# A change to a kernel

A Trainium2 kernel in raw Bass. Each change is traced through the code before it is run; then its result is given, and at the end why.

## The inputs

From the reference program:

~~~python
D_MODEL = 2048
BATCH = 1
SEQ = 256
DEPTH = 1
CHUNK = 64
Q_BLOCK = 128
PLE_DIM = 256
FOX_HEADS = 8
FOX_HEAD_DIM = D_MODEL // 16
GLA_HEADS = 4
GLA_KEY_DIM = D_MODEL // 16
GLA_VAL_DIM = D_MODEL // 8
GLA_GATE_RANK = 16
GLA_GATE_TAU = 16.0
D_FF = ((8 * D_MODEL // 3 + 255) // 256) * 256
EPS = 1e-6
FOX_W = FOX_HEADS * FOX_HEAD_DIM
GLA_KW = GLA_HEADS * GLA_KEY_DIM
GLA_VW = GLA_HEADS * GLA_VAL_DIM
IN_SPLITS = (FOX_W, FOX_W, FOX_W, FOX_HEADS, GLA_KW, GLA_KW, GLA_VW, GLA_VW, GLA_GATE_RANK)
D_IN = sum(IN_SPLITS)
kernel_name = "hybrid_fox_gla_macaron_ple"
_drawn_inputs = setup_inputs
def setup_inputs(seed: int = 0) -> dict:
    key = jax.random.key(seed)
    ks = iter(jax.random.split(key, 32))
    f32 = jnp.float32
    def w(shape, fan_in):
        return jax.random.normal(next(ks), (DEPTH,) + shape, f32) * (fan_in ** -0.5)
    def gain(shape):
        return 1.0 + 0.05 * jax.random.normal(next(ks), shape, f32)
    def bias(shape, mean=0.0, std=0.01):
        return mean + std * jax.random.normal(next(ks), shape, f32)
    return {
        "x": jax.random.normal(next(ks), (BATCH, SEQ, D_MODEL), f32),
        "p": jax.random.normal(next(ks), (DEPTH, BATCH, SEQ, PLE_DIM), f32),
        "ffn1_norm": gain((DEPTH, D_MODEL)),
        "ffn1_w_gate": w((D_MODEL, D_FF), D_MODEL),
        "ffn1_w_up": w((D_MODEL, D_FF), D_MODEL),
        "ffn1_w_down": w((D_FF, D_MODEL), D_FF),
        "mix_norm": gain((DEPTH, D_MODEL)),
        "w_in": w((D_MODEL, D_IN), D_MODEL),
        "fox_forget_bias": bias((DEPTH, FOX_HEADS), mean=3.0, std=0.1),
        "gla_gate_up": w((GLA_GATE_RANK, GLA_KW), GLA_GATE_RANK),
        "gla_gate_bias": bias((DEPTH, GLA_KW)),
        "gla_head_norm": gain((DEPTH, GLA_VAL_DIM)),
        "w_branch_fox": w((FOX_W, D_MODEL), FOX_W),
        "w_branch_gla": w((GLA_VW, D_MODEL), GLA_VW),
        "w_merge_gate": w((D_MODEL, 2 * D_MODEL), D_MODEL),
        "b_merge_gate": bias((DEPTH, 2 * D_MODEL)),
        "w_out": w((D_MODEL, D_MODEL), D_MODEL),
        "ffn2_norm": gain((DEPTH, D_MODEL)),
        "ffn2_w_gate": w((D_MODEL, D_FF), D_MODEL),
        "ffn2_w_up": w((D_MODEL, D_FF), D_MODEL),
        "ffn2_w_down": w((D_FF, D_MODEL), D_FF),
        "ple_norm": gain((DEPTH, D_MODEL)),
        "w_ple_proj": w((PLE_DIM, D_MODEL), PLE_DIM),
        "w_ple_gate": w((D_MODEL, D_MODEL), D_MODEL),
        "final_norm": gain((D_MODEL,)),
    }
def setup_inputs(seed=0):
    import zlib
    import numpy as np
    out = dict(_drawn_inputs(seed))
    spreads = {}
    factors = {'fox_forget_bias': 43.144,
     'gla_gate_bias': 8.0,
     'gla_head_norm': 4.05,
     'b_merge_gate': 8.0,
     'ffn2_norm': 3.282,
     'ple_norm': 143.998}
    for name, (base, spread) in spreads.items():
        noise = np.random.default_rng([zlib.crc32(name.encode()), seed]).standard_normal(out[name].shape)
        drawn = base * np.exp(spread * noise) if base else spread * noise
        out[name] = __import__('jax').numpy.asarray(drawn.astype(out[name].dtype))
    for name, factor in factors.items():
        out[name] = (out[name] * factor).astype(out[name].dtype)
    return out
~~~

## The kernel

This version passes the check below. Parts that the changes do not touch are left out, as marked.

~~~python
from collections import namedtuple
from contextlib import ExitStack
import numpy as np
import concourse.bass as bass
from concourse import mybir
P = 128
F32 = mybir.dt.float32
F32R = mybir.dt.float32r
ALU = mybir.AluOpType
ACT = mybir.ActivationFunctionType
AX_X = mybir.AxisListType.X
TOK = 256
# ... lines 13 to 22 left out
DV = 256
RANK = 16
TAU = 16.0
CHUNK = 64
EPS = 1e-6
COLS = 512
BK = 2
RING = 4
NEG = -3.0e38
FQ, FK, FV, GQ, GK, GV, GR = 0, 8, 16, 24, 28, 32, 40
SLABS = 48
FLOG = 3 * HEADS * DH
GLA0 = FLOG + HEADS
GDOWN = GLA0 + 2 * GH * DK + 2 * GH * DV
THIN = HEADS + RANK
THIN_FOX = 32
# ... lines 39 to 45 stand in the diff
FULL = 2
MIX = 4
NEXT_OF = {"ffn1": "project", "ffn2": "ple"}
FIRST = {"ffn1": 1, "ffn2": 0}
Pair = namedtuple("Pair", "kind part n units kt0")
def ffn_pairs():
    pairs, j = [], 0
    for part, ups in enumerate(PARTS):
        kt0 = 4 * sum(PARTS[:part])
        pairs += [Pair("up", part, j + n, UNITS, 4 * n) for n in range(ups)]
        pairs += [Pair("down", part, n, 2 * ups, kt0) for n in range(2)]
        j += ups
    return pairs
FFN = ffn_pairs()
LAST_DOWN = len(FFN) - 1
LAST_UP = [i for i in range(LAST_DOWN) if FFN[i].kind == "up" and FFN[i + 1].kind == "down"]
PAIR = {"ffn1": FFN + [Pair("mix", None, n, UNITS, 0) for n in range(MIX)], "ffn2": FFN}
# ... lines 63 to 69 stand in the diff
def stage_of(ffn, i):
    b, a = shared_units(ffn, i), shared_units(ffn, i + 1)
    plain = [("S", i, u) for u in range(b, PAIR[ffn][i].units)]
    own = []
    for u in range(b):
        own.append(("B", i, u))
        if len(plain) > 2:
            own.append(plain.pop(0))
    own += plain
    if a:
        own = [*own[:-1], *[("A", i + 1, u) for u in range(a)], own[-1]]
    return own
def ffn_items(ffn):
    return sum(len(stage_of(ffn, i)) for i in range(FIRST[ffn], len(PAIR[ffn])))
def sum_made_at(i):
    return 4 if FFN[i].part == len(PARTS) - 1 else 2
def steps_early(name, stage, k):
    pair = PAIR[name][stage[0].pair]
    return pair.kind == "down" and pair.units == 6 and stage[k].kind == "A" and stage[k].unit == 0
# ... lines 89 to 92 left out
PHASES = {
    "ffn1": (2 * len(PAIR["ffn1"]), None), "project": (12 - 2 * MIX, 8), "merge": (8, 8), "branch": (8, 4), "out": (4, 8),
    "ffn2": (2 * len(PAIR["ffn2"]), None), "ple": (4, 9),
}
PLE_GROUPS = (("E", 0, 0, "acc0"), ("E", 1, 1, "fox"), ("G", 0, 2, "acc2"), ("E", 2, 10, "fox"),
# ... lines 98 to 105 left out
    turn, t = {}, 0
    for name, n in TURNS.items():
        turn[name] = t
        t += n
    return block, group, turn, b
SKIP_STAGES = (2, 8, 13, 11)
def ring_order(stage_of_item, size, first):
    count = len(stage_of_item)
    skips = (size - 1 - first - (count - 1)) % size
    skip_at = [stage_of_item.index(i) for i in SKIP_STAGES[:skips]]
    assert len(skip_at) == skips
    order, at = [], first
    for n in range(count):
        if n in skip_at:
            at += 1
        order.append(at % size)
# ... lines 122 to 135 stand in the diff
            stage = []
            for kind, pair, u in stage_of(name, i):
                q = quads[at - b0]
                raw, r_free, r_split, r_count, trio, t_free, t_count, step = None, 0, 0, 0, None, 0, 0, 0
                if kind != "B":
                    raw = slots[slot]
                    slot += 1
                    counts["raw"][raw] += 1
                    r_free, r_split, r_count = raw_free[raw], raw_split[raw], counts["raw"][raw]
                    raw_free[raw], raw_split[raw] = at + 1, 0
# ... lines 146 to 152 stand in the diff
                    t_free, t_count, step = trio_free[trio], counts["trio"][trio], steps
                if kind == "B":
                    trio = trio_of[pair, u]
                    trio_free[trio] = at + 1
                stage.append(Item(kind, pair, u, at, q, quad_free[q], raw, r_free, r_split, r_count, trio, t_free, t_count, step))
                quad_free[q] = at + 1
                at += 1
            made.append(stage)
        stages[name] = made
        split_after = [max(quad_free[n], raw_free[2 + n]) for n in range(2)]
        after[block[NEXT_OF[name]]] = (raw_free[0:2], split_after)
    return stages, after
def build(nc, x, x_turned, all_gains, p, ffn1_up, ffn1_w_down, w_in,
          fox_forget_bias, gla_gate_up, gla_gate_bias, w_branch_fox, w_branch_gla,
          w_merge_gate, b_merge_gate, w_out, ffn2_up, ffn2_w_down,
          w_ple_proj, w_ple_gate, final_norm, cum_rows, out):
# ... lines 169 to 172 left out
        for name, later in NEXT_OF.items():
            if blk >= BLOCK[later]:
                n -= padded(ffn_items(name))
        return n // RING + 1
    def split_after(blk):
        first = blk - blk % RING
        return AFTER[first][1][blk % RING // 2] if first in AFTER else blk - RING + 1
    ADDED = {}
    for name, first in FIRST.items():
        for i in range(first, len(PAIR[name])):
            if shared_units(name, i):
                ADDED[name, i] = len(ADDED) + 1
    ROWS = {"down1": GROUP["ffn1"] + 2 * (LAST_DOWN - 1), "out": GROUP["out"], "down2": GROUP["ffn2"] + 2 * (LAST_DOWN - 1)}
    UP_TURN = {"ffn1": TURN["up1"], "ffn2": TURN["up2"]}
    def item_counts(name, it):
        end = BLOCK[NEXT_OF[name]]
# ... lines 189 to 200 stand in the diff
        def sb(name, shape, dt=F32):
            return ctx.enter_context(nc.sbuf_tensor(name, shape, dt))
        def shared(*views):
            size, made = 0, []
            for name, shape, dt in views:
                with nc.sbuf_tensor(name, shape, dt) as made_one:
                    made.append(made_one)
                n = 4
                for s in shape[1:]:
                    n *= s
                size = max(size, n)
            sb(views[0][0] + "_room", [P, size // 4])
            return made
        def sem(name):
            return ctx.enter_context(nc.semaphore(name))
        h = sb("h", [P, TT, D])
        x_both, more2, more2_r, ple_room = shared(("x_both", [P, 2 * KD, TOK], F32R), ("more2", [P, 16, COLS], F32),
                                        ("more2_r", [P, 16, COLS], F32R), ("ple_room", [P, 8, TT, COLS], F32))
        x_hi, x_lo = x_both[:, 0:KD, :], x_both[:, KD:, :]
        slab_r, slab = shared(("slab_r", [P, SLABS, TOK], F32R), ("slab", [P, SLABS, TT, P], F32))
# ... lines 221 to 226 stand in the diff
        w_hi = sb("w_hi", [P, RING, BK, COLS], F32R)
        scratch = sb("scratch", [P, TT, COLS])
        ident = sb("ident", [P, P])
        causal, up_to = corner[:, 0:3 * P], corner[:, 3 * P:4 * P]
        later_in_chunk, ones, thin_rows = corner[:, 4 * P:5 * P], corner[:, 5 * P:6 * P], corner[:, 6 * P:8 * P]
        in_chunk = sb("in_chunk", [P, 2])
        gains = sb("gains", [P, 4 * KD + 2])
        minus_half = sb("minus_half", [P, 2])
        sumsq = sb("sumsq", [P, TT, 4])
        meansq = sb("meansq", [P, TT])
        rstd = sb("rstd", [P, TT])
        room_flat = room[:, :, :].rearrange("p a c -> p (a c)")
        def in_room(first, size):
            return room_flat[:, first:first + size]
        merge_bias = in_room(0, 2 * COLS).rearrange("p (a c) -> p a c", a=2)
# ... lines 242 to 252 left out
        decay = sb("decay", [P, GH * 4])
        gla_sumsq, gla_meansq, gla_rstd = sb("gla_sumsq", [P, 2]), sb("gla_meansq", [P, 2]), sb("gla_rstd", [P, 2])
        def tiles_in(ring):
            return ring[:, :, :, :].rearrange("p r b c -> p (r b) c")
        def more(name):
            return (more1, more1_r) if name == "ffn1" else (more2, more2_r)
        def hi_quad(name, q):
            return tiles_in(w_hi)[:, 4 * q:4 * q + 4, :] if q < 2 else more(name)[1][:, 4 * q - 4:4 * q, :]
        def tall(name, q, split):
            if q < 2:
                return tiles_in((raw, raw_r)[split])[:, 4 * q:4 * q + 4, :]
            if q < 4:
                return tiles_in((lo_raw, w_lo)[split])[:, 4 * q - 8:4 * q - 4, :]
            return more(name)[split][:, 0:4, :]
        def later_tiles(name, trio, split):
            if trio == 0:
# ... lines 269 to 287 stand in the diff
        thin_flat = gates[:, 6, :, :].rearrange("p t c -> p (t c)")
        thin_raw = thin_flat[:, 0:KD * THIN].rearrange("p (k c) -> p k c", k=KD)
        thin_w = y_r[:, 0:8, :].rearrange("p a (b c) -> p (a b) c", c=P)
        gate_up = gates[0:RANK + 1, 5, 0, :]
        down_t = gates[0:32, 5, 1, 0:TOK]
        embedding = ple_room[:, 0:4, :, :]
        final_gain = ple_room[:, 4:6, :, :].rearrange("p g t c -> p (g t c)")
        p_tm = slab[:, 12:14, :, :].rearrange("p a b c -> p (a b c)").rearrange("p (t c) -> p t c", t=TT)
        p_hi, p_lo = slab_r[:, 14:16, :], slab_r[:, 28:30, :]
        acc = [ctx.enter_context(nc.psum_tensor(f"acc{i}", [P, COLS], F32)) for i in range(4)]
        turn_bank = [ctx.enter_context(nc.psum_tensor(f"turn{i}", [P, COLS], F32)) for i in range(2)]
        fox_bank = [ctx.enter_context(nc.psum_tensor(f"fox{i}", [P, COLS], F32)) for i in range(2)]
        x_banks, y_banks = acc, [*turn_bank, *fox_bank]
        def banks_of(name, pair):
# ... lines 302 to 308 stand in the diff
        raw_full = [sem(f"raw_full{i}") for i in range(RING)]
        hi_split = sem("hi_split")
        lo_split = sem("lo_split")
        multiplied = sem("multiplied")
        read_out = sem("read_out")
        turned = sem("turned")
        turned_hi = sem("turned_hi")
        turned_lo = sem("turned_lo")
        x_full = [sem(f"x_full{i}") for i in range(4)]
        x_t_full = [sem(f"x_t_full{i}") for i in range(len(X_CHUNKS))]
        gains_full = sem("gains_full")
        first_raw, first_hi, first_lo = sem("first_raw"), sem("first_hi"), sem("first_lo")
        warm_ready = sem("warm_ready")
        ident_ready, consts = sem("ident_ready"), sem("consts")
        pool_chain = sem("pool_chain")
        silu_done = sem("silu_done")
# ... lines 325 to 354 left out
        def _(sp):
            def slot_free(blk):
                first = blk - blk % RING
                if first in AFTER:
                    sp.wait_ge(multiplied, AFTER[first][0][blk % RING // 2])
                else:
                    sp.wait_ge(lo_split, blk - RING + 1)
            def load(blk, src):
                if blk >= RING:
                    slot_free(blk)
                sp.dma_start(raw[:, blk % RING, :, :], src.rearrange("(k p) c -> p k c", p=P))\
                  .then_inc(raw_full[blk % RING], 32)
            def feed_forward(name, w_up, w_down):
                if name == "ffn1":
                    sp.dma_start(raw[:, 0, 0, :], w_up[0, 0, :, 0, :]).then_inc(first_raw, 16)
                    sp.dma_start(raw[:, 0, 1, :], w_up[0, 0, :, 2, :]).then_inc(raw_full[0], 32)
                    for j in range(1, FIRST_BLOCKS):
                        if j >= RING:
                            slot_free(j)
                        sp.dma_start(raw[:, j % RING, :, :], w_up[0, j // 2, :, j % 2::2, :])\
# ... lines 375 to 379 left out
                        if j % 2 == 0 and 6 <= j < 14:
                            c = (j - 6) // 2
                            columns = slice(COLS * c, COLS * (c + 1))
                            sp.dma_start(h[:, :, columns], x_tm[:, :, columns]).then_inc(x_full[c], 16)
                for stage in STAGES[name]:
                    for it in stage:
                        pair = PAIR[name][it.pair]
# ... lines 387 to 390 left out
                        if it.raw_free > 0:
                            sp.wait_ge(multiplied, it.raw_free)
                        to = tall(name, it.raw, 0)
                        if pair.kind == "up":
                            source = w_up[pair.n, it.unit]
                            first, second = source[:, 0:2, :], source[:, 2:4, :]
                        else:
                            r = (pair.kt0 + BK * it.unit) * P
                            col = 2 * COLS * pair.n + (HEADS if pair.kind == "mix" and 2 * COLS * pair.n >= FLOG else 0)
                            w, columns = w_in if pair.kind == "mix" else w_down, slice(col, col + 2 * COLS)
                            source = w[0, r:r + BK * P, columns].rearrange("(k p) c -> p k c", p=P)
                            first, second = [w[0, r + k * P:r + (k + 1) * P, columns]
# ... lines 403 to 405 left out
                        if it.kind == "S":
                            sp.dma_start(to, source).then_inc(tall_full[it.raw], 16)
                        if it.kind == "A":
                            sp.dma_start(to[:, 0:3:2, :], first).then_inc(tall_full[it.raw], 16)
                            if it.trio_free > 0:
                                sp.wait_ge(multiplied, it.trio_free)
                            sp.dma_start(later_tiles(name, it.trio, 0)[0][:, 0:2, :], second).then_inc(trio_full[it.trio], 16)
            def plain(blk, w, row, col):
                load(blk, w[0, row:row + BK * P, col:col + COLS])
            feed_forward("ffn1", ffn1_up, ffn1_w_down)
            for g in range(2 * MIX, 12):
                for j in range(8):
                    plain(BLOCK["project"] + 8 * (g - 2 * MIX) + j, w_in, BK * P * j, COLS * g + HEADS)
            for g in range(8):
                for j in range(8):
                    plain(BLOCK["merge"] + 8 * g + j, w_merge_gate, BK * P * j, COLS * g)
            for c in range(4):
                for n, w in enumerate((w_branch_fox, w_branch_gla)):
                    for j in range(4):
                        plain(BLOCK["branch"] + 8 * c + 4 * n + j, w, BK * P * j, COLS * c)
            for g in range(4):
                for j in range(8):
                    plain(BLOCK["out"] + 8 * g + j, w_out, BK * P * j, COLS * g)
            feed_forward("ffn2", ffn2_up, ffn2_w_down)
            for kind, c, first, _ in PLE_GROUPS:
                if kind == "E":
                    plain(BLOCK["ple"] + first, w_ple_proj, 0, COLS * c)
                else:
                    for j in range(8):
                        plain(BLOCK["ple"] + first + j, w_ple_gate, BK * P * j, COLS * c)
            def store(t, c):
                columns = slice(COLS * c, COLS * (c + 1))
# ... lines 438 to 447 left out
        def _(pool):
# ... lines 449 to 462 left out
            pool.wait_ge(multiplied, BLOCK["project"])
# ... lines 464 to 488 left out
            def load_bias(g):
                if g >= 2:
                    pool.wait_ge(read_out, GROUP["merge"] + g - 1)
                pool.dma_start(merge_bias[:, g % 2, :],
                               b_merge_gate[0:1, COLS * g:COLS * (g + 1)].to_broadcast([P, COLS]))\
# ... lines 494 to 529 left out
            last_part = next(i for i, pair in enumerate(FFN) if pair.part == len(PARTS) - 1)
            pool.wait_ge(multiplied, STAGES["ffn2"][last_part][0].at)
            pool.dma_start(p_tm, p[0, 0].rearrange("(t p) c -> p t c", p=P)).then_inc(tail_full, 16)
            pool.wait_ge(multiplied, BLOCK["ple"])
# ... lines 534 to 540 left out
        def _(act):
# ... lines 542 to 546 left out
            def split(blk, slot, full):
                act.wait_ge(raw_full[slot], 32 * full)
                if not isinstance(blk, int) or blk >= RING:
                    act.wait_ge(multiplied, split_after(blk) if isinstance(blk, int) else blk - RING + 1)
                nc.scalar.activation(w_hi[:, slot, :, :], raw[:, slot, :, :], ACT.Copy).then_inc(hi_split, 1)
            def splits(blk, j0, j1, full=None):
                for j in range(j0, j1):
                    if full is None:
                        split(blk + j, (blk + j) % RING, filled(blk + j))
                    else:
                        split(blk + j, j % RING, full + j // RING)
# ... lines 558 to 567 left out
            def square_tile(c, t):
                made = nc.scalar.activation(scratch[:, t, :], h[:, t, COLS * c:COLS * (c + 1)], ACT.Square,
# ... lines 570 to 575 left out
            def silu(after, name, pair):
                act.wait_ge(multiplied, after)
# ... lines 578 to 585 left out
            def split_item(name, it):
                if it.kind == "S":
                    act.wait_ge(tall_full[it.raw], 16 * it.raw_count)
                if it.kind == "A":
                    act.wait_ge(steps_made, it.step)
                act.wait_ge(multiplied, it.quad_free)
# ... lines 592 to 596 left out
                last.then_inc(hi_split, item_counts(name, it))
            def copy_parts(name, pair):
                last_shared = [it for it in STAGES[name][pair - 1 - FIRST[name]] if it.kind == "A"][-1]
                act.wait_ge(multiplied, last_shared.at + 1)
# ... lines 601 to 621 left out
            def feed_forward(name, normed, hi, gain, rows=None, p_turn=False):
                for n, stage in enumerate(STAGES[name]):
                    i = FIRST[name] + n
                    for k, it in enumerate(stage):
                        split_item(name, it)
                        if k == 0 and shared_units(name, i):
                            copy_parts(name, i)
                        if k == 0 and i == LAST_DOWN + 1:
                            turn_rows("down" + name[-1], 2, hi, gain)
                        if k == 2 and i == LAST_DOWN + 1:
                            turn_rows("down" + name[-1], 3, hi, gain)
                        if k == 1 and i > 0 and PAIR[name][i - 1].kind == "up":
                            if i == 1:
                                act.wait_ge(rstd_done, normed)
                            silu(stage[0].at, name, i - 1)
                        if k == 1 and i > 0 and PAIR[name][i - 1].kind == "mix":
# ... lines 638 to 644 stand in the diff
                        if i + 1 in LAST_UP and k == sum_made_at(i) + 1:
                            split_sums(name, i + 2, 0)
                        if i + 1 in LAST_UP and k == sum_made_at(i) + 4 and shared_units(name, i + 2) == HS:
                            split_sums(name, i + 2, 1)
                        if i in LAST_UP and k == 3:
                            split_sums(name, i + 1, shared_units(name, i + 1) - 1)
                        if i == LAST_DOWN and k == 3:
                            if p_turn:
                                turn_plain(TURN["p"], TURN["p"] % 2, p_hi)
                            turn_rows("down" + name[-1], 0, hi, gain)
                        if i == LAST_DOWN and k == 5:
                            turn_rows("down" + name[-1], 1, hi, gain)
            def project_out(after, banks, slab0, func=ACT.Copy):
                act.wait_ge(multiplied, after)
                for t in range(TT):
                    last = nc.scalar.activation(slab[:, slab0:slab0 + 4, t, :],
# ... lines 661 to 663 left out
            def mix_out(name, pair, after):
                n = PAIR[name][pair].n
                if n == 0:
                    act.wait_ge(rstd_done, 2)
                for ct in range(2):
                    project_out(after, banks_of(name, pair)[2 * ct:2 * ct + 2], 8 * n + 4 * ct)
# ... lines 670 to 686 left out
            nc.scalar.activation(w_hi[:, 0, 0, :], raw[:, 0, 0, :], ACT.Copy).then_inc(first_hi, 1)
# ... lines 688 to 691 left out
            nc.scalar.activation(w_hi[:, 0, 1, :], raw[:, 0, 1, :], ACT.Copy).then_inc(hi_split, 1)
            x_part(1)
            for j in range(1, FIRST_BLOCKS):
# ... lines 695 to 700 left out
                split(b + j, j % RING, j // RING + 1)
# ... lines 702 to 713 left out
            mix_out("ffn1", LAST_DOWN + MIX, start)
# ... lines 715 to 849 left out
            feed_forward("ffn2", 3, y_r, 3 * KD, rows=lambda: turn_rows("out", 3, y_r, 2 * KD), p_turn=True)
            def ple_gate(c):
                _, _, first, banks = next(x for x in PLE_GROUPS if x[:2] == ("G", c))
                if c > 0:
                    act.wait_ge(gained, TT * c)
                act.wait_ge(multiplied, BLOCK["ple"] + first + 8)
# ... lines 856 to 858 left out
            def ple_embedding(c):
                _, _, first, banks = next(x for x in PLE_GROUPS if x[:2] == ("E", c))
                act.wait_ge(multiplied, BLOCK["ple"] + first + 1)
# ... lines 862 to 864 left out
            def square_last(c):
                act.wait_ge(sumsq_done, 16 + c)
                for t in range(TT):
                    act.wait_ge(gained, 2 * c + t + 1)
                    last = nc.scalar.activation(turn_bank[t][:, :], h[:, t, COLS * c:COLS * (c + 1)], ACT.Square,
# ... lines 870 to 899 left out
            for t in range(TT):
# ... lines 901 to 904 left out
                nc.scalar.activation(turn_bank[t][:, :], h[:, t, 3 * COLS:], ACT.Square, scale=D ** -0.5,
# ... lines 906 to 908 left out
                nc.scalar.activation(h[:, t, 0:COLS], embedding[:, 0, t, :], ACT.Copy, scale=rstd[:, t:t + 1])\
                    .then_inc(out_ready_act, 1)
            act.wait_ge(out_ready_act, TT)
            act.dma_start(out_tm[:, 1, 0:COLS], h[:, 1, 0:COLS]).then_inc(stored, 16)
            act.wait_ge(out_ready_dve, 3 * TT)
            act.dma_start(out_tm[:, 1, COLS:2 * COLS], h[:, 1, COLS:2 * COLS]).then_inc(stored, 16)
        @block.vector
        def _(dve):
# ... lines 917 to 921 left out
            def split(blk, slot):
                dve.wait_ge(hi_split, blk + 1)
                nc.vector.tensor_tensor(w_lo[:, slot, :, :], raw[:, slot, :, :], w_hi[:, slot, :, :].bitcast(F32),
                                        ALU.subtract).then_inc(lo_split, 1)
            def splits(blk, j0, j1, slot0=None):
                for j in range(j0, j1):
                    split(blk + j, (blk + j) % RING if slot0 is None else (slot0 + j) % RING)
# ... lines 929 to 945 left out
            def hidden_out(name, pair):
                banks = banks_of(name, pair)
                for ct in range(2):
                    silus[0] += 1
                    dve.wait_ge(silu_done, silus[0])
                    for t in range(TT):
                        part = scratch[:, t, ct * TOK:(ct + 1) * TOK]
                        last = nc.vector.scalar_tensor_tensor(out=part, in0=banks[2 * ct + t][:, TOK:], scalar=rstd[:, t:t + 1],
                                                              in1=part, op0=ALU.mult, op1=ALU.mult)
# ... lines 955 to 962 left out
            def split_item(name, it):
# ... lines 964 to 969 left out
                last.then_inc(lo_split, item_counts(name, it))
            def make_steps(name, it):
                dve.wait_ge(tall_full[it.raw], 16 * it.raw_count)
                dve.wait_ge(trio_full[it.trio], 16 * it.trio_count)
                q, later = tall(name, it.raw, 0), later_tiles(name, it.trio, 0)
# ... lines 975 to 989 left out
            def make_sums(name, pair, u, hi=None, lo=None):
                if last_added[0] > 0:
                    dve.wait_ge(combined, last_added[0])
                if PAIR[name][pair].kind == "down":
                    first_up = sum(PARTS[:PAIR[name][pair].part])
                    dve.wait_ge(turned_lo, UP_TURN[name] + 2 * first_up + u + 1)
                if PAIR[name][pair].kind != "down" or u >= FULL:
# ... lines 997 to 1014 left out
            def add_rows(c, banks, factor):
                for t in range(TT):
                    rows = h[:, t, COLS * c:COLS * (c + 1)]
# ... lines 1018 to 1020 left out
            def rows_out(c, after, factor):
                dve.wait_ge(multiplied, after)
# ... lines 1023 to 1026 left out
            def feed_forward(name, hi, lo, next_hi, next_lo, gain, first_rows=None, later_rows=None, p_turn=False):
                for n, stage in enumerate(STAGES[name]):
                    i = FIRST[name] + n
                    for k, it in enumerate(stage):
# ... lines 1031 to 1033 left out
                        if k == 0 and n == 0 and first_rows:
                            first_rows()
                        if k == 0 and shared_units(name, i):
                            combine(name, i)
                        if k == 0 and i == LAST_DOWN + 1:
                            dve.wait_ge(multiplied, it.at)
                            add_rows(3, banks_of(name, LAST_DOWN)[2:4], 0.5)
                            turn_rows("down" + name[-1], 2, next_hi, next_lo, gain)
                        if k == 2 and i == LAST_DOWN + 1:
                            turn_rows("down" + name[-1], 3, next_hi, next_lo, gain)
                            mean_square(1)
                        if k == 1 and i > 0 and PAIR[name][i - 1].kind == "up":
                            hidden_out(name, i - 1)
                        if k == 1 and i > 0 and PAIR[name][i - 1].kind == "down" and i <= LAST_DOWN:
                            dve.wait_ge(multiplied, stage[0].at)
                            for ct in range(2):
# ... lines 1050 to 1058 stand in the diff
                        if k == turned_at(stage) and i > 0 and PAIR[name][i - 1].kind == "up":
                            turn_hidden(name, i - 1)
                        if i + 1 in LAST_UP and k == sum_made_at(i):
                            make_sums(name, i + 2, 0)
                        if i + 1 in LAST_UP and k == sum_made_at(i) + 1:
                            split_sums(name, i + 2, 0)
                        if i + 1 in LAST_UP and k == sum_made_at(i) + 3 and shared_units(name, i + 2) == HS:
                            make_sums(name, i + 2, 1)
                        if i in LAST_UP and k == 2:
                            u = shared_units(name, i + 1) - 1
                            make_sums(name, i + 1, u, slab_r[:, 0:HID, :], slab_r[:, HID:2 * HID, :])
                        if i + 1 in LAST_UP and k == sum_made_at(i) + 4 and shared_units(name, i + 2) == HS:
                            split_sums(name, i + 2, 1)
                        if i in LAST_UP and k == 3:
                            split_sums(name, i + 1, shared_units(name, i + 1) - 1)
                        if i == LAST_DOWN and k == 3:
                            if p_turn:
                                turn_plain(TURN["p"], TURN["p"] % 2, p_hi, p_lo)
                            turn_rows("down" + name[-1], 0, next_hi, next_lo, gain)
                        if i == LAST_DOWN and k == 5:
                            turn_rows("down" + name[-1], 1, next_hi, next_lo, gain)
                    if i == LAST_DOWN:
                        dve.wait_ge(half_done, 1 if name == "ffn1" else 2)
                        add_rows(2, banks_of(name, LAST_DOWN)[0:2], 0.5)
# ... lines 1083 to 1088 left out
            nc.vector.tensor_tensor(w_lo[:, 0, 0, :], raw[:, 0, 0, :], w_hi[:, 0, 0, :].bitcast(F32), ALU.subtract)\
# ... lines 1090 to 1093 left out
            nc.vector.tensor_tensor(w_lo[:, 0, 1, :], raw[:, 0, 1, :], w_hi[:, 0, 1, :].bitcast(F32), ALU.subtract)\
# ... lines 1095 to 1097 left out
            for j in range(1, FIRST_BLOCKS):
# ... lines 1099 to 1103 left out
                split(b + j, j % RING)
# ... lines 1105 to 1151 left out
            def merge_out(g, after):
                dve.wait_ge(multiplied, after)
# ... lines 1154 to 1238 left out
            def branch_a_out(c, after):
                dve.wait_ge(multiplied, after)
# ... lines 1241 to 1244 left out
            def branch_b_out(c, after):
                dve.wait_ge(multiplied, after)
# ... lines 1247 to 1296 left out
            feed_forward("ffn2", y_r, y_r[:, KD:, :], y_r, y_r[:, KD:, :], 3 * KD,
                         first_rows=lambda: rows_out(3, BLOCK["ffn2"], 1.0), later_rows=last_turns, p_turn=True)
            def ple_out(c):
                dve.wait_ge(embedded, c + 1)
                columns = slice(COLS * c, COLS * (c + 1))
# ... lines 1302 to 1326 left out
            for t in range(TT):
                rows = h[:, t, 3 * COLS:]
# ... lines 1329 to 1332 left out
                nc.vector.tensor_tensor(embedding[:, 3, t, :], rows, final_gain[:, 3 * COLS:], ALU.mult).then_inc(gained, 1)
# ... lines 1334 to 1336 left out
                for c in (2, 3, 1):
                    nc.vector.tensor_scalar(h[:, t, COLS * c:COLS * (c + 1)], embedding[:, c, t, :], rstd[:, t:t + 1],
                                            None, ALU.mult).then_inc(out_ready_dve, 1)
        @block.tensor
        def _(pe):
            def blocks(blk, bank, hi, lo, j0, j1, nb, slot0=None, tiles=None, banks=None):
                for j in range(j0, j1):
# ... lines 1344 to 1356 left out
                    last.then_inc(multiplied, 1)
# ... lines 1358 to 1387 left out
            def plain_part(name, it, ct, hi, lo, primed):
                banks, whole, rest = banks_of(name, it.pair), hi_quad(name, it.quad), lo_parts(name, it)[0]
                for k in range(BK):
                    for t in range(TT):
                        tok, kt = slice(t * P, (t + 1) * P), BK * it.unit + k
                        last = product(banks[2 * ct + t][:, :], hi(kt)[:, tok], lo(kt)[:, tok], whole[:, 2 * k + ct, :],
                                       rest[:, 2 * k + ct, :], not primed and kt == 0,
                                       not primed and kt == BK * PAIR[name][it.pair].units - 1, primed)
                return last
            def shared_products(name, it, hi, lo):
                banks, whole = banks_of(name, it.pair), hi_quad(name, it.quad)
                rest = [part[:, n, :] for part in lo_parts(name, it) for n in range(part.shape[1])]
                first, second = BK * it.unit, BK * it.unit + 1
                t0, t1 = slice(0, P), slice(P, TOK)
                sum_hi, sum_lo = sums_of(name, it.pair, it.unit)
                if it.kind == "A":
                    of_tokens = ((hi(first)[:, t0], lo(first)[:, t0], 0), (sum_hi[:, 0, :], sum_lo[:, 0, :], 2),
                                 (sum_hi[:, 2, :], sum_lo[:, 2, :], 1), (sum_hi[:, 1, :], sum_lo[:, 1, :], 3))
                    begin, end = it.unit == 0, it.unit == shared_units(name, it.pair) - 1
# ... lines 1407 to 1416 left out
            def feed_forward(name, x_pair, first_rows=None, p_turn=False):
                down_turn = "down" + name[-1]
                for n, stage in enumerate(STAGES[name]):
                    i = FIRST[name] + n
                    primed = shared_units(name, i) > 0
                    hidden_turned = UP_TURN[name] + 2 * PAIR[name][i - 1].n + 2 if i > 0 and PAIR[name][i - 1].kind == "up" else None
                    if primed:
                        pe.wait_ge(combined, ADDED[name, i])
                    for k, it in enumerate(stage):
                        operand = hidden_of if PAIR[name][it.pair].kind == "down" else x_pair
                        pe.wait_ge(lo_split, it.at + 1)
                        if it.kind == "A":
                            if it.unit == 0 and i > 0:
# ... lines 1430 to 1432 left out
                                if i == LAST_DOWN + 1:
                                    pe.wait_ge(turned_lo, TURN[down_turn] + TURNS[down_turn])
                            pe.wait_ge(sums_lo, sum_number(name, it.pair, it.unit) + 1)
                            shared_products(name, it, *operand).then_inc(multiplied, 1)
                        if it.kind == "B":
                            shared_products(name, it, *operand).then_inc(multiplied, 1)
                        if it.kind == "S":
                            if PAIR[name][i].kind == "down" and hidden_turned and it.unit >= PAIR[name][i].units - 2:
                                pe.wait_ge(turned_lo, hidden_turned)
                            if i == LAST_DOWN and k == len(stage) - 2:
                                continue
                            if i == LAST_DOWN and k == len(stage) - 1:
                                before_last = stage[k - 1]
                                plain_part(name, before_last, 0, *operand, primed)
                                plain_part(name, it, 0, *operand, primed).then_inc(half_done, 1)
                                plain_part(name, before_last, 1, *operand, primed).then_inc(multiplied, 1)
                                plain_part(name, it, 1, *operand, primed).then_inc(multiplied, item_counts(name, it))
                                continue
                            for ct in range(2):
                                if name == "ffn2" and n == 0 and k == 0:
                                    pe.wait_ge(read_out, GROUP[name] - 1 + ct)
                                if name == "ffn2" and n == 0 and ct == 0:
                                    pe.wait_ge(turned_lo, TURN["out"] + it.unit + 1)
                                if i == LAST_DOWN + 1 and k == 0:
                                    pe.wait_ge(read_out, ROWS[down_turn] + 3 + ct)
                                if i == LAST_DOWN + 1 and ct == 0:
                                    pe.wait_ge(turned_lo, TURN[down_turn] + it.unit + 1)
                                last = plain_part(name, it, ct, *operand, primed)
                            last.then_inc(multiplied, 1)
                        if n == 0 and k == 0 and first_rows:
                            first_rows()
                        if i == LAST_DOWN + 1 and k == 0:
                            turn_rows(down_turn, 3)
                        if k == 2 and hidden_turned:
                            turn_hidden(name, i - 1)
                        if i == LAST_DOWN and k == 1:
                            if p_turn:
                                pe.wait_ge(read_out, ROWS[down_turn] + 1)
                                pe.wait_ge(tail_full, 16)
                                turn(TURN["p"], TURN["p"] % 2, lambda k, tok: p_tm[:, tok, k * P:(k + 1) * P])
                            turn_rows(down_turn, 0)
                        if i == LAST_DOWN and k == 3:
                            turn_rows(down_turn, 1)
                    if i == LAST_DOWN:
                        turn_rows(down_turn, 2)
            x_of = of(x_hi, x_lo)
            def first_tiles(kt, hi, w):
                for t in range(TT):
# ... lines 1481 to 1498 left out
            first_tiles(1, x_lo, w_hi).then_inc(multiplied, 1)
            for j in range(1, FIRST_BLOCKS):
# ... lines 1501 to 1508 left out
                last.then_inc(multiplied, 1)
# ... lines 1510 to 1693 left out
            feed_forward("ffn2", y_of, first_rows=lambda: turn_rows("out", 3), p_turn=True)
            p_of = of(p_hi, p_lo)
            for kind, c, first, banks in PLE_GROUPS:
                start, at = BLOCK["ple"] + first, ple_banks[banks]
# ... lines 1698 to 1725 left out
        "fox_forget_bias", "gla_gate_up", "gla_gate_bias", "w_branch_fox",
        "w_branch_gla", "w_merge_gate", "b_merge_gate", "w_out",
        "ffn2_up", "ffn2_w_down", "w_ple_proj", "w_ple_gate", "final_norm"]
def laid_out(inputs):
    given = dict(inputs)
    x = given["x"][0]
    given["x_turned"] = x.T.reshape(KD, P, TOK).transpose(1, 0, 2)
    norms = [given[n][0].reshape(-1, P) for n in ("ffn1_norm", "mix_norm", "ffn2_norm", "ple_norm", "gla_head_norm")]
    given["all_gains"] = np.concatenate(norms).T
    half = COLS // 2
    for ffn in ("ffn1", "ffn2"):
        both = np.stack([given[f"{ffn}_w_gate"][0].reshape(UNITS, BK, P, -1, 2, half),
                         given[f"{ffn}_w_up"][0].reshape(UNITS, BK, P, -1, 2, half)], axis=5)
        given[f"{ffn}_up"] = both.transpose(3, 0, 2, 1, 4, 5, 6).reshape(-1, UNITS, P, 2 * BK, COLS)
    return given
# ... lines 1741 to 1747 stand in the diff
        a = np.ascontiguousarray(given[name])
        arrays[f"in_{name}"] = a
        args.append(nc.dram_tensor(f"in_{name}", a.shape, mybir.dt.from_np(a.dtype), kind="ExternalInput").ap())
    args.append(nc.dram_tensor("cum_rows", (HEADS, TOK), F32, kind="Internal").ap())
    args.append(nc.dram_tensor("out_0", (1, TOK, D), F32, kind="ExternalOutput").ap())
    build(nc, *args)
    r = run_bass_kernel_spmd(nc, [arrays], core_ids=[0])
    return r.results[0]["out_0"]
~~~

## The check

Each version is built for the chip and then run in the instruction-level simulator with its race detector on. The run must end, and the outputs must be finite and agree with the reference within bounds. A version can fail by a data race, a semaphore race, a deadlock, NaN or inf, wrong values, a read of memory that it has not written, or a refusal by the build. The simulator fills memory that was never written with NaN and refuses most reads of bytes that still belong to an earlier tile.

## Change 1, to the kernel above

~~~diff
--- before.py
+++ after.py
@@ -39,7 +39,8 @@
 FIRST_BLOCKS = 16
 X_CHUNKS = ((0, 1), (1, 2), (2, 3), (3, 4), (4, 6), (6, 8))
 UNITS = KD // BK
-US, HS = 3, 3
+US = {"up": 3, "mix": 4}
+TRIOS, HS = 4, 3
 QUADS = 4
 TALL = 5
 HID = 16
@@ -63,7 +64,7 @@
 def shared_units(ffn, i):
     if i <= FIRST[ffn] or i >= len(PAIR[ffn]) or i == LAST_DOWN + 1:
         return 0
-    return down_shared(PAIR[ffn][i].part) if PAIR[ffn][i].kind == "down" else US
+    return down_shared(PAIR[ffn][i].part) if PAIR[ffn][i].kind == "down" else US[PAIR[ffn][i].kind]
 def down_shared(part):
     return HS if PARTS[part] == 4 else HS - 1
 Item = namedtuple("Item", "kind pair unit at quad quad_free raw raw_free raw_split raw_count trio trio_free trio_count step")
@@ -122,14 +123,14 @@
         at += 1
     return order
 def item_tables(block):
-    counts, steps, stages, after = {"raw": [0] * TALL, "trio": [0] * US}, 0, {}, {}
+    counts, steps, stages, after = {"raw": [0] * TALL, "trio": [0] * TRIOS}, 0, {}, {}
     for name, first in FIRST.items():
         b0 = block[name] + (FIRST_BLOCKS if name == "ffn1" else 0)
         early = block[name]
         kinds = [(i, kind) for i in range(first, len(PAIR[name])) for kind, _, _ in stage_of(name, i)]
         quads = ring_order([i for i, _ in kinds], QUADS, 2 if name == "ffn1" else 0)
         slots = ring_order([i for i, kind in kinds if kind != "B"], TALL, 4 if name == "ffn1" else 0)
-        quad_free, trio_free = [b0 - 2, b0, early, early], [early] * US
+        quad_free, trio_free = [b0 - 2, b0, early, early], [early] * TRIOS
         raw_free, raw_split = [0, 0, b0 - 2, b0, early], [b0 - 2, b0, 0, 0, 0]
         slot, at, made, trio_of = 0, b0, [], {}
         for i in range(first, len(PAIR[name])):
@@ -146,7 +147,7 @@
                 if kind == "A":
                     steps += 1
                     held = [trio_of[pair, n] for n in range(u)]
-                    trio = min((t for t in range(US) if t not in held),
+                    trio = min((t for t in range(TRIOS) if t not in held),
                                key=lambda t: trio_free[t])
                     trio_of[pair, u] = trio
                     counts["trio"][trio] += 1
@@ -189,12 +190,12 @@
         return end - it.at if it is STAGES[name][-1][-1] else 1
     def sum_number(name, pair, u):
         downs = sum(down_shared(part) for part in range(len(PARTS)))
-        first = (US + downs + US) * (name == "ffn2")
+        first = (US["up"] + downs + US["mix"]) * (name == "ffn2")
         if PAIR[name][pair].kind == "up":
             return first + u
         if PAIR[name][pair].kind == "mix":
-            return first + US + downs + u
-        return first + US + sum(down_shared(n) for n in range(PAIR[name][pair].part)) + u
+            return first + US["up"] + downs + u
+        return first + US["up"] + sum(down_shared(n) for n in range(PAIR[name][pair].part)) + u
     x_tm = x[0].rearrange("(t p) d -> p t d", p=P)
     out_tm = out[0].rearrange("(t p) d -> p t d", p=P)
     with ExitStack() as ctx:
@@ -221,6 +222,7 @@
         gates, y_r, more1, more1_r = shared(("gates", [P, 8, TT, COLS], F32), ("y_r", [P, 2 * KD, TOK], F32R),
                                             ("more1", [P, 16, COLS], F32), ("more1_r", [P, 16, COLS], F32R))
         room, room_r = shared(("room", [P, 11, COLS], F32), ("room_r", [P, 11, COLS], F32R))
+        spare, spare_r = shared(("spare", [P, 5, COLS], F32), ("spare_r", [P, 5, COLS], F32R))
         corner, corner_r = shared(("corner", [P, 2 * COLS], F32), ("corner_r", [P, 2 * COLS], F32R))
         raw, raw_r = shared(("raw", [P, RING, BK, COLS], F32), ("raw_r", [P, RING, BK, COLS], F32R))
         w_lo, lo_raw = shared(("w_lo", [P, RING, BK, COLS], F32R), ("lo_raw", [P, RING, BK, COLS], F32))
@@ -269,19 +271,23 @@
                 return (more(name)[split][:, 12:15, :],)
             if trio == 1:
                 return ((room, room_r)[split][:, 8:11, :],)
+            if trio == 3:
+                return ((spare, spare_r)[split][:, 2:5, :],)
             return (corner, corner_r)[split].rearrange("p (a c) -> p a c", a=2), more(name)[split][:, 15:16, :]
         def raw_parts(name, it):
             return later_tiles(name, it.trio, 0) if it.kind == "B" else (tall(name, it.raw, 0),)
         def lo_parts(name, it):
             return later_tiles(name, it.trio, 1) if it.kind == "B" else (tall(name, it.raw, 1),)
-        s_hi = room_r[:, 0:3, :].rearrange("p u (s c) -> p u s c", s=4)
-        s_lo = room_r[:, 3:6, :].rearrange("p u (s c) -> p u s c", s=4)
+        s_hi = [*[room_r[:, u, :] for u in range(3)], spare_r[:, 0, :]]
+        s_lo = [*[room_r[:, 3 + u, :] for u in range(3)], spare_r[:, 1, :]]
         hid_hi = slab_r[:, 2 * HID:2 * HID + 2 * HS, :].rearrange("p (u a) (b c) -> p u (a b) c", u=HS, b=2)
         hid_lo = slab_r[:, 2 * HID + 2 * HS:2 * HID + 4 * HS, :].rearrange("p (u a) (b c) -> p u (a b) c", u=HS, b=2)
         hid_full = slab[:, 2 * HID + 4 * HS:2 * HID + 4 * HS + 4, :, :].rearrange("p (u a) b c -> p u a (b c)", u=FULL)
         m1_copy, m5_copy = room[:, 6, :], room[:, 7, :]
         def sums_of(name, pair, u):
-            return (hid_hi[:, u], hid_lo[:, u]) if PAIR[name][pair].kind == "down" else (s_hi[:, u], s_lo[:, u])
+            if PAIR[name][pair].kind == "down":
+                return hid_hi[:, u], hid_lo[:, u]
+            return tuple(s[u].rearrange("p (s c) -> p s c", s=4) for s in (s_hi, s_lo))
         x_t = slab[:, SLABS - KD:, :, :].rearrange("p k t c -> p k (t c)")
         warm = scratch[:, 0, :]
         log_a = gates[:, 7, :, :]
@@ -302,7 +308,7 @@
             first_set = pair % 2 == 0 if pair <= LAST_DOWN else PAIR[name][pair].n % 2 == 0
             return x_banks if first_set else y_banks
         tall_full = [sem(f"tall_full{i}") for i in range(TALL)]
-        trio_full = [sem(f"trio_full{i}") for i in range(US)]
+        trio_full = [sem(f"trio_full{i}") for i in range(TRIOS)]
         steps_made, parts_copied, combined = sem("steps_made"), sem("parts_copied"), sem("combined")
         half_done = sem("half_done")
         sums_made, sums_hi, sums_lo = sem("sums_made"), sem("sums_hi"), sem("sums_lo")
@@ -638,7 +644,7 @@
                             mix_out(name, i - 1, stage[0].at)
                         if k == 1 and n == 0 and rows:
                             rows()
-                        if (n == 0 or i == LAST_DOWN + 1) and 3 <= k <= 5:
+                        if (n == 0 or i == LAST_DOWN + 1) and 0 <= k - 3 < shared_units(name, i + 1):
                             split_sums(name, i + 1, k - 3)
                         if k == turned_at(stage) and i > 0 and PAIR[name][i - 1].kind == "up":
                             turn_hidden(name, i - 1)
@@ -1050,9 +1056,9 @@
                                 add_rows(2 * FFN[i - 1].n + ct, banks_of(name, i - 1)[2 * ct:2 * ct + 2], 0.5)
                         if k == 1 and n == 0 and later_rows:
                             later_rows()
-                        if (n == 0 or i == LAST_DOWN + 1) and 3 <= k <= 5:
+                        if (n == 0 or i == LAST_DOWN + 1) and 0 <= k - 3 < shared_units(name, i + 1):
                             split_sums(name, i + 1, k - 3)
-                        if (n == 0 or i == LAST_DOWN + 1) and 2 <= k <= 4:
+                        if (n == 0 or i == LAST_DOWN + 1) and 0 <= k - 2 < shared_units(name, i + 1):
                             make_sums(name, i + 1, k - 2, hi, lo)
                         if k + 2 < len(stage) and steps_early(name, stage, k + 2):
                             make_steps(name, stage[k + 2])
@@ -1741,7 +1747,7 @@
 def kernel(**inputs):
     import concourse.bacc as bacc
     from concourse.bass_utils import run_bass_kernel_spmd
-    nc = bacc.Bacc("TRN2", target_bir_lowering=False, num_devices=1)
+    nc = bacc.Bacc("TRN2", target_bir_lowering=False, num_devices=1, dynamic_dma_scratch_size=4096)
     arrays, args = {}, []
     given = laid_out({n: np.asarray(a) for n, a in inputs.items()})
     for name in _INS:
~~~

### Trace

1. The hunks, in order:
   - Constants: `US` becomes `{"up": 3, "mix": 4}`, and `TRIOS = 4` is new.
   - `shared_units`: a mix pair gets 4 shared units.
   - `item_tables`: four trio slots, in the counts, in the free list and in the choice of trio.
   - `sum_number`: sums are numbered with 3 for up and 4 for mix.
   - SBUF: new `spare`/`spare_r`, `[P, 5, COLS]`.
   - `later_tiles`: trio 3 is `spare[:, 2:5]`. `s_hi`/`s_lo` become lists whose fourth entries are `spare_r[:, 0]` and `spare_r[:, 1]`. `sums_of` reshapes per unit.
   - `trio_full`: one more semaphore.
   - ScalarE and VectorE: the `k` windows for `split_sums` and `make_sums` follow `shared_units`.
   - `kernel`: `dynamic_dma_scratch_size=4096`.

2. Space. Is there room for 5 * 512 * 4 = 10240 more bytes per partition?
   - Printed buffers before the change: h 16384, x_both room 32768, slab 49152, gates 32768, room 22528, corner 4096, raw + w_lo + w_hi 49152, scratch 4096, ident 512, small ones about 416. The sum is 211872.
   - The Trainium skill's SBUF page gives 224 KiB active, less 16 KiB of descriptor scratch: 212992 bytes. After the change the printed sum is 222112, against 229376 - 4096 = 225280.
   - Anything unprinted fitted before. The growth of 10240 is below the 12288 freed, so space closes.
   - The smaller ring serves GpSimd DMAs such as `p_tm` (256 rows) and `merge_bias` (128 rows), which are modest. Nothing printed contradicts 4096.

3. The pair list. D_FF = 5632 and each up pair covers 512 hidden columns, so there are 11 up pairs. `PARTS` is not printed, but the 4 in `down_shared` and `pair.units == 6` fit parts of 4, 4 and 3.
   - Pairs: ups 0-3, downs 4-5, ups 6-9, downs 10-11, ups 12-14, downs 15-16. `LAST_DOWN` = 16 and mix pairs are 17-20.
   - Pair 17 has 0 shared units; 18, 19 and 20 now have 4 each.

4. Sums for the mix pairs, stage i = 17. The stage is seven S, four A, one S (12 items).
   - VectorE makes sums 0-3 at k = 2..5, and both engines split them at k = 3..6. The first A is at k = 7. PE waits `sums_lo` at `sum_number + 1`.
   - `sum_number` for mix is 3 + downs + u, with u up to 3; ffn2 then starts at 3 + downs + 4. That matches the number of sums made.
   - For stage 1 (and ffn2's stage 0) the next pair is an up with 3 shared units, so the windows are as before. This closes.

5. Trio choice. For u = 3, `held` has three entries and `range(TRIOS)` leaves one, so `min` is not empty. Trio 3 uses spare tiles 2-4, and the sums use tiles 0 and 1, so they are disjoint. Reuse waits on `it.trio_free`, and `trio_full` has four entries. The shared views are F32/F32R, as for `room`. This closes.

6. Item counts of ffn1, over stages 1..20.
   - Units: ups 1-3 give 24, downs 4-5 give 16, ups 6-9 give 32, downs 10-11 give 16, ups 12-14 give 24, downs 15-16 give 12, mix gives 32. Total 156.
   - Each shared unit adds one item, since it is both an A and a B: ups 2, 3, 6-9, 12-14 give 9 * 3 = 27; downs give 4 * 3 + 2 * 2 = 16; mix gives 3 * 4 = 12, formerly 9.
   - Before: 156 + 27 + 16 + 9 = 208, a multiple of `RING` = 4. After: 211, which is not.
   - `ring_order` for quads: skips = (4 - 1 - 2 - 210) % 4 = 3, taken at stages 2, 8, 13, all present; the assertion holds. The S and A items number 156 as before, so tall slots keep their order.

7. What happens to the leftover block number? `padded(ffn_items(name))` is used for block counting; its body is left out. Phases must begin at a multiple of 4: `raw[:, blk % RING]`, `first = blk - blk % RING` and `first in AFTER` with `after[block[NEXT_OF[name]]]` all need it. So 211 pads to 212, and `BLOCK["project"]` = 16 + 212 = 228. The last item is at 16 + 210 = 226.

8. Who raises the semaphores over the padding? `item_counts` returns `end - it.at` for the last item: 228 - 226 = 2 (formerly 224 - 223 = 1).
   - ScalarE: `last.then_inc(hi_split, item_counts(name, it))` gives 2, so hi_split reaches 228.
   - VectorE: `last.then_inc(lo_split, item_counts(name, it))` gives 2, so lo_split reaches 228.
   - TensorE: `item_counts` appears only in the branch `if i == LAST_DOWN and k == len(stage) - 1`. The last stage of ffn1 is i = 20, an ordinary mix stage, whose last item is an S ending in `last.then_inc(multiplied, 1)`.
   - So `multiplied` stands at 227 when ffn1 ends, where the tables expect 228.

9. Does ffn2 make up for it? It has 8 + 124 units, and 30 + 16 shared, so 178 items, padded to 180. Its last stage is `LAST_DOWN`, which increments by 2, exactly its own padding. The missing one stays missing. Lines 1510-1693 of TensorE are left out, but they are unchanged, and an extra increment there would have miscounted when the padding was 0.

10. Consequence. `multiplied` is one low from project on, so its waits are met late, not early; that gives no new race.
    - Entering project: raw slots wait for `raw_free` of at most 227, and w_hi for `split_after` of at most 227, both met. A wait for 228 is met only once TensorE finishes a later block; whether that stalls at once depends on unprinted lines.
    - At ffn2 a cycle is printed. VectorE's `rows_out(3, BLOCK["ffn2"], 1.0)` waits for `multiplied` at `BLOCK["ffn2"]`, one more than all earlier blocks give.
    - TensorE's first item there does ct = 0, then for ct = 1 waits `read_out` at `GROUP["ffn2"]`, the release of the last out group by that same `rows_out`. Its `multiplied` increment comes only after ct = 1. Each waits for the other.
    - Should that numbering differ, ScalarE's last ple split still waits on `multiplied` for a total that is never reached.

11. Weighing. Space, trio slots, sum numbering and the new windows close. The fourth mix unit makes ffn1 211 items long, and the padding count is given to `hi_split` and `lo_split` but not to `multiplied`. That shortage is the same on every schedule, and at the latest the start of ffn2 or the tail waits for ever. The forecast is a deadlock; the residual doubt lies in the unprinted `padded` and the omitted TensorE lines.

Verdict before the run: it deadlocks (chance of passing: 4 in 100).

### Result

The version deadlocked.

~~~text
DeadlockException: Deadlock detected!
simulate(): machine quiescent with 43 timeline(s) still parked — deadlock:
  core 0 I-1379: parked on SemWait { wait: SyncWait { sync_type: semaphore, id: 147, ant_name: Some("meansq_done"), wait_mode: sem_ge_imm, wait_value: Some(3), wait_reg: None }, receive_overhead_ns: 35 }
  core 0 I-14134: parked on SemWait { wait: SyncWait { sync_type: semaphore, id: 123, ant_name: Some("read_out"), wait_mode: sem_ge_imm, wait_value: Some(66), wait_reg: None }, receive_overhead_ns: 29 }
  core 0 I-3057: parked on SemWait { wait: SyncWait { sync_type: semaphore, id: 122, ant_name: Some("multiplied"), wait_mode: sem_ge_imm, wait_value: Some(388), wait_reg: None }, receive_overhead_ns: 8 }
~~~

## Trying a fix

Steps 8 and 10 found it: 388 on `multiplied` equals `BLOCK["ffn2"]` (228 + 32 + 64 + 32 + 32), and 66 on `read_out` equals `GROUP["ffn2"]`. `meansq_done` at 3 likely waits behind them. TensorE's ordinary last item needs `item_counts`.

~~~diff
--- before.py
+++ after.py
@@ -1465,5 +1465,5 @@
                                     pe.wait_ge(turned_lo, TURN[down_turn] + it.unit + 1)
                                 last = plain_part(name, it, ct, *operand, primed)
-                            last.then_inc(multiplied, 1)
+                            last.then_inc(multiplied, item_counts(name, it))
                         if n == 0 and k == 0 and first_rows:
                             first_rows()
~~~

`item_counts` returns 2 only for ffn1's closing mix item and 1 for every other item here, so `multiplied` reaches 228 at project and 388 at ffn2. The closing item of ffn2 keeps its own branch. No memory is added. The residual risk is a fault in the fourth mix unit's values or in the ffn2 tail, which the deadlock hid; the printed numbering and slots close, so a pass is likely. Chance of passing: 88 in 100.

The patched version passed the check.

The run confirms the cause and the one-line cure; the patched version was not run on a chip. The whole of change 1 stays, and neither overlap nor ordering is given up: the extra count is raised by the product that already closes the stage. No second fault showed behind the deadlock. That `meansq_done` waited behind the cycle rests on left-out lines; the pass agrees with it. The printed lines show no other place to mend.

## Why change 1 failed

The rule comes from the code: a counter indexed by block must cover a phase's padding as well as its items. Before the change ffn1 had 208 items, so the count at its last item was 1 and TensorE's line was right. A chip would hang too (not run): the missing increment does not depend on timing, and the Trainium skill's page on hangs lists unsatisfiable semaphore waits as a cause.

The trace in hindsight. The forecast was right. Step 8 decided it, and the cycle of step 10 is the one that stopped the run. Step 9 is false where it says "increments by 2, exactly its own padding". With 178 items padded to 180, the last is at 388 + 177 = 565 and the end at 568, so `item_counts` gives 3: one for the item and two for padding. Its conclusion stands.
Step 7 rested on the unprinted body of `padded`, and step 3 on the unprinted `PARTS`; the result agrees with both. Step 10 left open where the stall comes; the result settles it at the start of ffn2, where the groups before it number 42 + 4 + 8 + 8 + 4 = 66. The build got as far as simulation, so the buffers of step 2 fit, and the patched version passed with the same buffers.

To carry over. When a change alters how many items a padded phase holds, recompute the remainder and check that each engine's semaphore counted in blocks gets the padding of every phase, not only of the phases that were padded before: with the phase's last item, or after it but before a wait that needs it.
